# A change to a kernel

A Trainium2 kernel in raw Bass. Each change is traced through the code before it is run; then its result is given, and at the end why.

## The inputs

From the reference program:

~~~python
D_MODEL = 1024
BATCH = 1
SEQ = 512
DEPTH = 1
SSM_HEADS = 16
SSM_HEAD_DIM = 64
SSM_D_INNER = SSM_HEADS * SSM_HEAD_DIM
SSM_GROUPS = 2
SSM_STATE = 128
SSM_CONV_DIM = SSM_D_INNER + 2 * SSM_GROUPS * SSM_STATE
GDN_HEADS = 8
GDN_HEAD_K = 128
GDN_HEAD_V = 128
GDN_K_DIM = GDN_HEADS * GDN_HEAD_K
GDN_V_DIM = GDN_HEADS * GDN_HEAD_V
GDN_QKV_DIM = 2 * GDN_K_DIM + GDN_V_DIM
CONV_K = 4
CHUNK = 64
FFN_HIDDEN = -(-8 * D_MODEL // (3 * 256)) * 256
EPS = 1e-6
IN_SPLIT_SIZES = (SSM_D_INNER, SSM_CONV_DIM, SSM_HEADS,
                  GDN_QKV_DIM, GDN_V_DIM, GDN_HEADS, GDN_HEADS,
                  D_MODEL, D_MODEL)
IN_DIM = sum(IN_SPLIT_SIZES)
IN_SPLIT_IDX = tuple(int(i) for i in np.cumsum(IN_SPLIT_SIZES)[:-1])
_first_inputs = first_inputs
_narrow_inputs = first_inputs
HEAD_DIM = 64
RWKV_HEADS = 8
D_RWKV = RWKV_HEADS * HEAD_DIM
DECAY_LORA = 64
ICLR_LORA = 64
DECAY_SCALE = 0.606531
GN_EPS = 64e-5
ATT_HEADS = 8
D_ATT = ATT_HEADS * HEAD_DIM
def setup_inputs(seed=0):
    out = dict(first_inputs(seed))
    for name, value in second_inputs(seed + 1).items():
        if name != "x":
            out[name + "_2"] = value
    for name, value in third_inputs(seed + 2).items():
        if name != "x":
            out[name + "_3"] = value
    return out
def setup_inputs(seed=0):
    import zlib
    import numpy as np
    out = dict(_drawn_inputs(seed))
    spreads = {}
    factors = {'ssm_d': 3.338,
     'norm_w_2': 2.877,
     'w0_2': 3.382,
     'w_up_2': 3.684,
     'a0_2': 3.372,
     'a_up_2': 7.892,
     'k_k_2': 7.904,
     'r_k_2': 3.453,
     'gn_w_2': 6.388,
     'gn_b_2': 6.539,
     'q_gain_2': 8.0,
     'k_gain_2': 8.0,
     'w_b_out_2': 2.73,
     'ffn1_norm_3': 3.192,
     'mix_norm_3': 3.055,
     'a_ln_gain_3': 8.0,
     'a_ln_bias_3': 8.0,
     'a_b_s_3': 3.826,
     'b_q_norm_3': 6.55,
     'b_k_norm_3': 7.897,
     'b_lambda_q1_3': 64.0,
     'b_lambda_q2_3': 200.0,
     'b_lambda_k2_3': 8.0,
     'b_subln_3': 13.289,
     'ffn2_norm_3': 3.156}
    for name, (base, spread) in spreads.items():
        noise = np.random.default_rng([zlib.crc32(name.encode()), seed]).standard_normal(out[name].shape)
        drawn = base * np.exp(spread * noise) if base else spread * noise
        out[name] = __import__('jax').numpy.asarray(drawn.astype(out[name].dtype))
    for name, factor in factors.items():
        out[name] = (out[name] * factor).astype(out[name].dtype)
    return out
~~~

## The kernel

This version passes the check below. Parts that the changes do not touch are left out, as marked.

~~~python
import itertools
import math
from collections import namedtuple
import numpy as np
import concourse.bass as bass
from concourse import mybir
from contextlib import ExitStack
F32 = mybir.dt.float32
F32R = mybir.dt.float32r
I32 = mybir.dt.int32
ALU = mybir.AluOpType
ACT = mybir.ActivationFunctionType
AX = mybir.AxisListType
MUL, ADD, SUB, MAX, MIN = ALU.mult, ALU.add, ALU.subtract, ALU.max, ALU.min
# ... lines 15 to 18 left out
def constants():
# ... lines 20 to 44 left out
    inv = np.float32(500000.0) ** (-np.arange(0, 16, 2, dtype=np.float32) / np.float32(16))
    w = np.zeros((128, 1), np.float32)
    for b in (0, 8, 64, 72):
        w[b:b + 8, 0] = inv
    c["freq"] = w
    at, n = {}, 0
    for k, v in c.items():
        at[k] = (n, n + v.shape[1])
# ... lines 53 to 65 left out
WTS = {
# ... lines 67 to 69 left out
    "ada": (24, 8, 128), "pa": (17, 8, 128), "qkv2": (12, 8, 128), "gb": (4, 8, 128), "iq": (4, 8, 128),
# ... lines 71 to 79 left out
        self.sem, self.n, self.when, self.table = sem, 0, {}, None
    def begin(self):
        self.table, self.when, self.n = self.when if self.when else None, {}, 0
    def up(self, *event):
        self.n += 1
        if event:
            self.when[event] = self.n
        return self.sem, 1
    def now(self):
        return self.sem, self.n
    def at(self, *event):
        if self.table is None:
            return self.sem, 0
        return self.sem, self.table[event]
# ... lines 94 to 102 left out
    def wait_ge(self, sem, value):
        if value > self.had.get(id(sem), 0):
            self.had[id(sem)] = value
            if self.eng is not None:
                self.eng.wait_ge(sem, value)
class Dry:
    def it(self, *a, **kw):
        return self
    matmul = transpose = activation = tensor_tensor = tensor_scalar = scalar_tensor_tensor = it
    tensor_copy = reciprocal = tensor_tensor_scan = tensor_tensor_reduce = tensor_reduce = it
# ... lines 113 to 118 stand in the diff
    return ap.rearrange("p (a i) -> p a i", a=8)
NCN = constants()[0].shape[1]
CAT = constants()[1]
NW, NH, NT = 3, 4, 72
CH, AHEAD = 2, 2
SQ = (69, 70, 71)
# ... lines 125 to 152 left out
PART = dict(b_out=("a_out", (43, 44)), p_gdn=("p_ssm", YG[0:2]), b_proj=("a_proj", (66, 67)))
YD = tuple(range(34, 42))
GROUP = dict(b_out=4, b_out2=4, b_proj2=4)
# ... lines 156 to 161 left out
Inversion = namedtuple("Inversion", "U L d e p bx by bz levels")
Duo = namedtuple("Duo", "X Y Z nw w8 r k v lw a c kk m W sq mat tok inv z rs y g rr")
Attention = namedtuple("Attention", "X Y Z nw parts col name jv jq jk gains v q k e et o")
GS, RP, AS, INV = {}, {}, {}, {}
for h in range(8):
# ... lines 167 to 170 left out
    INV["g", h] = Inversion(U=s.kb, L=s.q, d=s.d, e=s.e, p=s.p, bx=s.X, by=s.Y, bz=s.Z, levels=3)
for p in range(4):
    b, xyz = (RS0, RS1)[p % 2], ((2, 3, 4), (5, 6, 7))[p % 2]
    RP[p] = Duo(*xyz, f"gw{p % 2}", r=b, k=b + 1, v=b + 2, lw=b + 3, a=b + 4, c=b + 5, kk=b + 6, m=b + 7, W=b + 8,
                 sq=b + 16, mat=((b + 9, b + 9, b + 3, b + 5), (b + 10, b + 10, b + 8, b + 16)),
                 tok=(b + 13, b + 14, b + 15), inv=(b + 11, b + 12), z=b + 4, rs=b + 1, y=b + 2, g=b + 3, rr=b + 5,
                 w8=f"w8{p % 2}")
    for hh in range(2):
        INV["r", p, hh] = Inversion(U=b + 9 + hh, L=b + (3, 13)[hh], d=b + (5, 14)[hh], e=b + (8, 15)[hh], p=b + 11 + hh, bx=xyz[0], by=xyz[1],
                               bz=xyz[2], levels=2)
# ... lines 181 to 189 left out
SMALL = dict(qk=1, nw=16, cs=8, mod=24, gc=8, hm=8, omu=17, al=24, iw=32, mx=8, lam=4, gm=24, gw0=32, gw1=32,
             nb0=4, nb1=4, w80=8, w81=8, aw0=64, aw1=64, ac0=4, ac1=4)
SMALL.update({k: PAT[k][1] - PAT[k][0] for k in HALVES})
NORM_OF = dict.fromkeys(("s_z", "s_xbc", "small", "g_qkv", "g_z", "gate_s", "gate_g"), 0)
NORM_OF.update(ff_in=1, f1g=4, f1u=4, in3=5, f2g=6, f2u=6)
NORM_OF.update(dict.fromkeys(("pa", "qkv2", "gb", "iq", "ik", "iw", "gm"), 3))
TAG = dict(p_ssm="yssm", p_gdn="ygdn", p_gdn2="ygdn2", w_out="m1", ff_dn="hid0", a_out="yr", b_out="yd", b_out2="yd2", w_o="m2", f1d="hid1", a_proj="yg",
# ... lines 197 to 220 left out
def IXN(qb, h):
    return 8 * (qb - 1) + h
def rm_bank(q, hh, i):
    return (q.X, q.Z)[hh] if i == 0 else ((q.X, q.Y), (q.Z, q.X), (q.Y, q.Z))[i - 1][hh]
SEG = {k: [[(x[0], float(x[1:])) for x in part.split("|")] for part in v.split()] for k, v in dict(
# ... lines 226 to 233 stand in the diff
    ry1="p.86 v.69", ry2a="s.61", ry2="p.89", ry2n="v2.4", ry3p="p.9", ry3="v2.9", rg="s.63", ixp="s.6", ixw="p.25 v.2",
    ixs="p.6 s.49 v.59", ixt="v1.4", ax="s.6", ap="s.6", av="p.44 s.6", an0="p.87", an1="s1.24", an2="v5.8", an2p="p.44",
    an3="s.6", sa="p.6 v1.46 s1.1", sb="v1.06", sc="p.27 s.44", sd="p.6", dg="s.6 v.69", do_="v.69", frq="p.44 v2.4", fr="p.44 v2.4",
    ft1="s.6 v.5", ft1s="s.63", ft1p="p.9", ft2="v4.1", ft2r="s.63", ft3="v1.44", fc1="p.9", fc2="v3.0", fc3="p.9", fc4="v.74", gv="s.6", gu="s.6", gvt="p.44 s1.13",
    gn="v1.33 s.81", gnn="v2.4", gn2="v1.4", gs="p.88 v1.38").items()}
HOP, SLACK, AHEAD_IN_CHAIN = 0.2, 0.3, 6
EVACUATE = ("conv", "sz", "hz", "gate", "branch", "part", "sh", "ax", "ap", "dg", "gv", "gu", "ixp", "ixw", "ixs", "gvt", "gs")
# ... lines 241 to 246 left out
AFTER = {
    "xd": lambda f: [("conv2", "xbc", f)] + [("cb", 0) if f == 0 else ("st", 0, 2) if f == 4 else ("xd", f - 1)],
    "bt": lambda g: [("conv2", "xbc", 8 + g), ("xd", 7) if g else ("sums", 3)],
    "cb": lambda g: [("conv2", "xbc", 10 + g), ("bt", g)] + ([("cm", 3, 1)] if g else []),
# ... lines 251 to 253 left out
    "che": lambda F, hh: [("ch", F, hh)], "cm": lambda F, hh: [("che", F, hh), ("cb", F // 4)],
    "sy": lambda F: [("cm", F, 0), ("cm", F, 1), ("sz", F), ("st", F // 4, 2)],
    "sn1": lambda g, f: [("sy", 4 * g + f)],
    "sn1p": lambda g, f: [("sn1", g, f), ("sn3", 3) if g else ("sums", 4)],
    "hq": lambda h: [("conv2", "qkv", 3 * h + 1)] + ([("ho2", h - 2)] if h >= 2 else [("hu", 0)] * h),
    "hn": lambda h: [("hqs", h)] + ([("branch", "p_ssm", 7, "gate_s", 7, M1[7], None)] if h >= 6 else []),
    "hnp": lambda h: [("hn", h)], "hg": lambda h: [("hq", h)], "hn2": lambda h: [("hnp", h)], "hb": lambda h: [("hn2", h)],
    "hu": lambda h: [("hb", h), ("hg", h)], "hk": lambda h: [("conv2", "qkv", 3 * h + 2), ("in_", 2, "g", h)],
    "hs1": lambda h, c: [("hs3", h, c - 1)], "hs2": lambda h, c: [("hs1", h, c) if c else ("hk", h)], "hs3": lambda h, c: [("hs2", h, c)],
    "ho": lambda h, c: [("hs3", h, c)], "hon": lambda h: [("ho", h, 3)], "hos": lambda h: [("hon", h)],
    "ho2": lambda h: [("hos", h), ("hz", h)] + ([("branch", "p_ssm", 7, "gate_s", 7, M1[7], None)] if h >= 4 else []),
    "i0": lambda *v: [("rm", v[1], 0) if v[0] == "r" else ("hu", v[1])],
    "il": lambda n, *v: ([("ix", n - 1) + v, ("ip", n - 1) + v] if n else [("i0",) + v]) + other("il", n, v),
    "ix": lambda n, *v: [("il", n) + v] + other("ix", n, v), "iu": lambda n, *v: [("in_", n) + v],
    "ip": lambda n, *v: [("il", n) + v] + ([("ip", n - 1) + v] if n else []) + other("ip", n, v),
    "it": lambda *v: [("ip", 2) + v], "iq": lambda n, *v: [("im", n - 1) + v if n else ("il", 2) + v],
    "im": lambda n, *v: [("iq", n) + v] * (n < 2) + [("in_", n - 1) + v if n else ("ip", 2) + v],
    "in_": lambda n, *v: [("im", n) + v, ("iu", n - 1) + v if n else ("it",) + v],
# ... lines 272 to 276 left out
    "s1": lambda p, c: [("s4", p, c - 1) if c else ("rz", p)], "s2": lambda p, c: [("s1", p, c)], "s4": lambda p, c: [("s2", p, c)],
    "s3": lambda p, c: [("s2", p, c)], "rg": lambda p: [("sh", 13 + p, RP[p].g)], "ry3p": lambda p: [("ry2n", p)],
    "ry3": lambda p: [("ry3p", p), ("rg", p)],
    "pair": lambda tag, k: {"yr": [("ry3", k), ("ixs", 3, 7)], "yd": [("do_", k)], "yd2": [("do_", k + 2)],
                              "ygdn": [("ho2", k), ("branch", "p_ssm", 7, "gate_s", 7, M1[7], None)]
# ... lines 282 to 284 left out
    "ixw": lambda: [("ixp", "iw", 0)], "ixs": lambda qb, h: [("ixp", "iq", 3), ("ixw",)],
# ... lines 286 to 289 left out
    "sa": lambda qb, *u: [("sc", m, qb - 1) + u for m in range(2 if u[0] == "d" else 1)] if qb else [("an3",) + u] + [("fr", u[1]), ("frq", u[1])] * (u[0] == "f"),
    "sb": lambda m, qb, *u: [("sa", qb) + u],
    "sc": lambda m, qb, *u: [("sb", m, qb) + u], "sd": lambda qb, *u: [("sc", m, qb) + u for m in range(2 if u[0] == "d" else 1)],
# ... lines 293 to 305 left out
def room(name, j):
    if name == "s_z":
        return [("sy", j - 1)] if j else []
    if name == "g_z":
        return [("hs3", j, 3)]
# ... lines 311 to 320 left out
    if name == "qkv2":
        return [("pair", "yr", j % 4 + 2)] if j % 4 < 2 else [("ry3", 2), ("ry3", 3), ("branch", "a_out", 7, "gm", 7, M2[7], None)]
# ... lines 323 to 339 left out
def merge(chains, *fills):
    out, end, n = [], {}, [0] * len(fills)
    left = [list(c) for c in chains]
    now = dict(p=0.0, v=0.0, s=0.0, g=0.0)
# ... lines 344 to 384 left out
        if pick is not None and (inside is None or pick[5][0] not in OPENERS):
# ... lines 386 to 390 left out
        when = now["p"]
# ... lines 392 to 404 left out
def inversion(v, levels):
    out = [("i0",) + v]
    for lev in range(3):
        out += [("il", lev) + v] + ([("ix", lev) + v] if lev < 2 else []) + [("ip", lev) + v]
    out += [("iq", 0) + v, ("it",) + v]
    for n in range(levels):
        out += [("im", n) + v] + ([("iu", n - 1) + v] if n else []) + ([("iq", n + 1) + v] if n + 1 < min(levels, 2) else []) + [("in_", n) + v]
    return out
def gdn_head(h):
    out = [("hq", h), ("hqs", h), ("hg", h), ("hn", h), ("hnp", h), ("hn2", h), ("hb", h), ("hu", h)]
    out += inversion(("g", h), 3) + [("hk", h)]
    for c in range(4):
        out += ([("hs1", h, c)] if c else []) + [("hs2", h, c), ("hs3", h, c), ("ho", h, c)]
    return out + [("hon", h), tiles("g_z", h, ("hz", h)), ("hos", h), ("ho2", h)]
def rwkv_pair(p):
# ... lines 420 to 422 left out
    out += [("rt", p, i) for i in range(3)] + [("rm", p, i) for i in (1, 2, 3)] + [("rz", p)]
# ... lines 424 to 429 left out
def dsa_job(f):
    u = ("d", f)
    out = attention(u)
    for qb in range(4):
        out += [("sa", qb) + u] + [(kind, m, qb) + u for kind in ("sb", "sc") for m in range(2)] + [("sd", qb) + u]
    return out + [("do_", f), ("pair", "yd", f) if f < 2 else ("pair", "yd2", f - 2)]
def diff_head(h):
    u = ("f", h)
    out = attention(u) + [("fr", h)]
    for qb in range(4):
        out += [("sa", qb) + u, ("sb", 0, qb) + u, ("sc", 0, qb) + u, ("sd", qb) + u]
# ... lines 441 to 444 left out
def residual(name, n):
    out = []
    norms = () if n is None else (2, 3) if n == 2 else (n,)
    for j in range(8):
# ... lines 449 to 451 left out
        for m in norms:
            out += [("sq", m, j)] + ([("acc", m, j)] if 1 <= j <= 6 else [])
# ... lines 454 to 474 left out
def gated(name, gname, g0, x, m=None, gates=True):
    out = []
    for j in range(8):
        if gates:
            out += tiles(gname, g0 + j, ("gate", gname, g0 + j, x[j]))
        out += tiles(name, j, ("branch", name, j, gname, g0 + j, x[j], m and m[j]))
    return out
def followed(name, gname, g0, x, m, tag):
    out = []
    for j in range(8):
        out += tiles(name, j, ("branch", name, j, gname, g0 + j, x[j], m[j])) + [("pair", tag, j - 2)] * (j > 1)
# ... lines 486 to 489 left out
def order():
# ... lines 491 to 524 left out
    ix = [("ixw",)] + [("ixs", qb, h) for qb in range(1, 4) for h in range(8)]
# ... lines 526 to 563 left out
def order_of_panels(steps):
    panel = [panel_of(s[1], s[2], CH * s[3]) for s in steps if first_of_panel(s)]
    out, loads, done, n = [], [], 0, 0
    for s in steps:
        if first_of_panel(s):
            while done < min(n + 1 + AHEAD, len(panel)):
                out.append(("split", done))
# ... lines 571 to 573 left out
        if s[0] == "splits":
            while done < s[1]:
                out.append(("split", done))
# ... lines 577 to 584 left out
    bank, before, had, pool, n = {}, {}, {}, (0, 1), 0
# ... lines 586 to 598 left out
def turns(steps):
    banks, had, out = dict(i0=("by",), il=("bx",), ix=("bz",), ip=("by",), it=("bx",), im=("bz",), in_=("bx",), iu=("by",)), {}, {}
    for s in steps:
        if s[0] in banks:
            v = s[1:] if s[0] in ("i0", "it") else s[2:]
# ... lines 604 to 616 left out
def build(nc, D, out):
    with ExitStack() as stack:
# ... lines 619 to 622 left out
        CN, PC, X = sbuf("CN", [128, NCN]), sbuf("PC", [128, NPC]), sbuf("X", [128, 8, 512])
# ... lines 624 to 630 left out
        bank = [stack.enter_context(nc.psum_tensor(f"bank{i}", [128, 512], F32))[:, :] for i in range(8)]
# ... lines 632 to 636 left out
        parts = dict(nw=sr[:, 0:8], gw0=sr[:, 8:24], gw1=sr[:, 24:40])
        def t(i):
            return tile[i]
# ... lines 640 to 655 left out
        s_l = {k: semaphore(f"s_load_{k}") for k in ("up", "gmlp", "diff")}
        STAGES = PN, NM, CV, SU, SS, IV, GD, BR, FF, RS, PR, AD, IX, RW, GM, DF, HF, AT = [
            Stage(semaphore, k) for k in ("panel", "norm", "conv", "sums", "ssm", "invert", "delta", "branch", "ffn", "residual",
                                          "pair", "ada", "index", "rwkv", "gmlp", "diff", "halves", "attention")]
        def free(name, j):
            of = {"s_xbc": CV.dve, "g_qkv": CV.dve, "small": SU.act, "s_z": SS.dve, "g_z": GD.dve, "gate_s": BR.act,
                  "gate_g": BR.act, "gm": BR.act, "pa": RW.dve, "ixw": IX.dve, "gb": AT.dve, "qkv2": AT.act, "gvt": GM.act,
                  "gsp": GM.dve, "ixs": IX.act, "iq": IX.act, "ik": IX.act, "iw": IX.act}
# ... lines 664 to 742 left out
        def tensor(e, w):
# ... lines 744 to 791 left out
            def transpose4(b, x):
                for m in range(4):
                    i = e.transpose(b[:, m * 128:m * 128 + 128], x[:, m * 128:m * 128 + 128], C("ident"))
                return i
            def quad(b, l, x):
                for m in range(4):
# ... lines 798 to 803 stand in the diff
                    w.wait_ge(*NM.dve.at("acc", n, 6))
                    token_sum(bank[NB[n]], t(SA[n][0]), 1, True, False).then_inc(*NM.pe.up("sum", n, 6))
                else:
                    w.wait_ge(*NM.act.at("sq", n, 7))
                    token_sum(bank[NB[n]], t(SA[n][2]), 1, False, True).then_inc(*NM.pe.up("sum", n, 7))
            def rmsp(n):
# ... lines 810 to 844 left out
            def cb(g):
                w.wait_ge(*CV.dve.at("out", "xbc", 10 + g))
                w.wait_ge(*SS.act.at("bt", g))
                quad(bank[5], t(XS[8 + g]), t(XS[10 + g])).then_inc(*SS.pe.up("cb", g))
# ... lines 849 to 861 left out
            def sy(F):
# ... lines 863 to 866 left out
                w.wait_ge(*SS.dve.at("cm", F, 0))
                w.wait_ge(*SS.dve.at("cm", F, 1))
                w.wait_ge(*SS.pool.at("cm", F, 1))
                for c in range(4):
                    s = slice(c * 128, c * 128 + 128)
                    for hh in range(2):
                        q = slice(64 * hh, 64 * hh + 64)
                        i = e.matmul(Y[q, s], v3(t(XD[F]))[:, c, q], t(S_CH[F % 2][hh][0])[:, s], start=True, stop=(c == 0))
                    for hh in range(2 if c else 0):
                        q = slice(64 * hh, 64 * hh + 64)
# ... lines 877 to 879 left out
            def sn1p(g, f):
                w.wait_ge(*SS.act.at("sq", g, f))
# ... lines 882 to 887 left out
            def corner(b, l, x, k):
                for m in range(4):
                    s = m * 128
                    i = e.matmul(b[0:64, s + 64:s + 128], l[k:k + 64, s:s + 64], x[k:k + 64, s + 64:s + 128], start=True, stop=True)
                return i
            def turn(*step):
                for (kind, *a), b in TURN.get(step, ()):
                    if kind in ("i0", "it"):
                        w.wait_ge(*IV.act.at("L" if kind == "i0" else "pt", tuple(a)))
                    else:
                        n, v = a[0], tuple(a[1:])
                        w.wait_ge(*(IV.act.at({"il": "e", "iu": "u"}[kind], v, n) if kind in ("il", "iu") else
                                    IV.dve.at({"ix": "d", "ip": "p", "im": "y", "in_": "m"}[kind], v, n)))
            def i0(*v):
                V_ = INV[v]
                for x in u_ready(v):
                    w.wait_ge(*x)
                turn("i0", *v)
                transpose4(bank[V_.by], t(V_.U)).then_inc(*IV.pe.up("L", v))
            def il(lev, *v):
                V_ = INV[v]
                w.wait_ge(*IV.dve.at("p0", v) if lev == 0 else IV.dve.at("d", v, lev - 1))
# ... lines 910 to 916 stand in the diff
                turn("ix", lev, *v)
                transpose4(bank[V_.bz], t(V_.e)).then_inc(*IV.pe.up("et", v, lev))
            def ip(lev, *v):
                V_ = INV[v]
# ... lines 921 to 927 stand in the diff
                turn("it", *v)
                transpose4(bank[V_.bx], t(V_.p)).then_inc(*IV.pe.up("pt", v))
            def im(n, *v):
                V_ = INV[v]
                if n < 2:
# ... lines 933 to 946 stand in the diff
                w.wait_ge(*IV.dve.at("m", v, n))
                turn("iu", n, *v)
                transpose4(bank[V_.by], t(V_.p)).then_inc(*IV.pe.up("u", v, n))
            def hq(h):
                q = GS[h]
# ... lines 952 to 969 left out
            def hu(h):
                q = GS[h]
                w.wait_ge(*GD.dve.at("kb", h))
                quad(bank[q.Z], t(q.k), t(q.kb)).then_inc(*GD.pe.up("bU", h))
                quad(bank[q.Y], t(q.k), t(q.q)).then_inc(*GD.pe.up("bQ", h))
            def hk(h):
# ... lines 976 to 979 left out
            def hs1(h, c):
                q = GS[h]
                s = slice(c * 128, c * 128 + 128)
                w.wait_ge(*GD.dve.at("S", h, c - 1))
                e.matmul(bank[(q.X, q.Y)[c % 2]][:, 0:128], t(q.k)[:, s], t(q.q)[:, 128 * (c % 2):128 * (c % 2) + 128],
                         start=True, stop=True).then_inc(*GD.pe.up("kS", h, c))
            def hs2(h, c):
# ... lines 987 to 992 stand in the diff
                q = GS[h]
                s = slice(c * 128, c * 128 + 128)
                vn = t(q.kb)[:, 128 + 128 * (c % 2):256 + 128 * (c % 2)]
                w.wait_ge(*GD.act.at("vn", h, c))
                if c < 3:
# ... lines 998 to 1022 left out
            def ixs(qb, h):
                W_ = 128 * (qb + 1)
                q = slice(64 * (h % 2), 64 * (h % 2) + 64)
                w.wait_ge(*IX.act.at("got", "iq", h // 2))
# ... lines 1027 to 1030 left out
            def ru(p):
# ... lines 1032 to 1036 left out
                for i in range(2):
                    g = slice(64 * i, 64 * i + 64)
                    j = e.matmul(bank[(q.X, q.Y)[i]], t(UPW)[g, p * 128:p * 128 + 128], t(WD)[g, :], start=True, stop=True)
                j.then_inc(*RW.pe.up("up", p))
            def r1p(p):
                q = RP[p]
                w.wait_ge(*RW.act.at("sqk", p))
                token_sum(bank[q.X], t(q.sq), 2, True, True).then_inc(*RW.pe.up("sum", p))
# ... lines 1045 to 1052 left out
            def rm(p, i):
# ... lines 1054 to 1067 left out
                for m in range(4):
                    s = slice(m * 128, m * 128 + 128)
                    for hh in range(2):
                        g = slice(64 * hh, 64 * hh + 64)
# ... lines 1072 to 1079 left out
            def s1(p, c):
                q = RP[p]
                tl, sc = c // 2, slice(c * 64, c * 64 + 64)
                g = slice(64 * (c % 2), 64 * (c % 2) + 64)
                Zc = t(q.z)[:, 128 * (c % 2):128 * (c % 2) + 128]
                b = bank[q.X]
                w.wait_ge(*(RW.dve.at("z", p, c - 1) if c else RW.pool.at("rs", p)))
# ... lines 1087 to 1090 left out
                e.matmul(b[g, 0:128], t(q.kk)[:, sc], Zc, start=True, stop=False)
                for hh in range(2):
                    cs = slice(64 * hh, 64 * hh + 64)
                    i = e.matmul(b[g, cs], t(q.mat[hh][2])[:, sc], v3(t(q.tok[0]))[:, tl, cs], start=False, stop=(hh == 1))
                i.then_inc(*RW.pe.up("s1", p, c))
            def s2(p, c):
                q = RP[p]
                sc = slice(c * 64, c * 64 + 64)
# ... lines 1099 to 1106 stand in the diff
                tl = c // 2
                g = slice(64 * (c % 2), 64 * (c % 2) + 64)
                w.wait_ge(*RW.dve.at("nu", p, c))
                e.matmul(bank[q.Y][:, 0:128], v3(t(q.tok[1]))[g, tl, :], v3(t(q.tok[0]))[g, tl, :], start=True, stop=False)
                e.matmul(bank[q.Y][:, 0:128], v3(t(q.tok[2]))[g, tl, :], t(q.rs)[g, 128:256], start=False,
                         stop=True).then_inc(*RW.pe.up("s4", p, c))
            def s3(p, c):
                q = RP[p]
                tl, sc = c // 2, slice(c * 64, c * 64 + 64)
# ... lines 1116 to 1118 left out
                e.matmul(Y[:, sc], Zc, t(q.r)[:, sc], start=True, stop=False)
                for hh in range(2):
                    hs = slice(64 * hh, 64 * hh + 64)
                    e.matmul(Y[hs, sc], v3(t(q.tok[0]))[:, tl, hs], t(q.mat[hh][3])[:, sc], start=False, stop=False)
                for hh in range(2):
                    hs = slice(64 * hh, 64 * hh + 64)
                    i = e.matmul(Y[hs, sc], t(q.rs)[:, 128 + 64 * hh:192 + 64 * hh], t(q.mat[hh][1])[:, sc], start=False,
# ... lines 1126 to 1131 left out
            def ry2(p):
                q = RP[p]
                w.wait_ge(*RW.act.at("sqy", p))
                token_sum(bank[q.Y], t(q.sq), 2, True, True).then_inc(*RW.pe.up("ysum", p))
# ... lines 1136 to 1158 left out
            def sa(qb, *u):
# ... lines 1160 to 1168 left out
                for m in range(2):
                    hs = slice(64 * m, 64 * m + 64)
# ... lines 1171 to 1173 left out
            def sc(m, qb, *u):
# ... lines 1175 to 1180 left out
            def sd(qb, *u):
                q = AS[u]
                heads = ((0, slice(0, 64)), (1, slice(64, 128))) if u[0] == "d" else ((0, slice(0, 128)),)
# ... lines 1184 to 1212 left out
            def ft1p(h):
                q = AS["f", h]
                w.wait_ge(*DF.act.at("sq", h))
                e.matmul(bank[q.Y], C("ones"), t(q.e[0]), start=True, stop=True).then_inc(*DF.pe.up("sum", h))
            def fc1(h):
                q = AS["f", h]
                w.wait_ge(*DF.act.at("sq", h))
# ... lines 1220 to 1224 left out
            do = dict(dense=dense, nsum=nsum, rmsp=rmsp, scaled=scaled, sums=sums, xd=xd, bt=bt, cb=cb, st=st, ch=ch, sy=sy,
                      sn1p=sn1p, sn2p=sn2p, i0=i0, il=il, ix=ix, ip=ip, it=it, im=im, in_=in_, iu=iu, hq=hq, hnp=hnp, hg=hg,
                      hb=hb, hu=hu, hk=hk, hs1=hs1, hs2=hs2, hs3=hs3, hos=hos, ada2=ada2, ixw=ixw, ixs=ixs, ru=ru, r1p=r1p,
                      r2p=r2p, r3p=r3p, rm=rm, rt=rt, s1=s1, s2=s2, s4=s4, s3=s3, ry1=ry1, ry2=ry2, ry3p=ry3p, av=av,
                      an0=an0, an2p=an2p, sa=sa, sc=sc, sd=sd, gvt=gvt, gs=gs, frq=frq, fr=fr, ft1p=ft1p, fc1=fc1, fc3=fc3)
            for kind, *a in ORDER:
                if kind in do:
                    do[kind](*a)
        def vector(e, w):
# ... lines 1234 to 1253 left out
            def newton_parts(g, x, xc, y, v, hi, lo, part=None, limit=None):
# ... lines 1255 to 1280 left out
                e.tensor_tensor(lo, y, hi.bitcast(F32), SUB).then_inc(*g.up())
            def acc(n, k):
                w.wait_ge(*NM.act.at("sq", n, k))
# ... lines 1284 to 1306 left out
            def h(n, k):
# ... lines 1308 to 1316 left out
                if k and (k % 2 or n == 3):
                    w.wait_ge(*NM.act.at("hi", n, k - 1))
                    if n == 3:
                        e.scalar_tensor_tensor(out=r(2 * k - 1), in0=t(SQ[(k - 1) % 3]), scalar=small["mod"][:, k - 1:k],
                                               in1=r(2 * k - 2).bitcast(F32), op0=ADD, op1=SUB).then_inc(*NM.dve.up("lo", n, k - 1))
                    else:
                        e.tensor_tensor(r(2 * k - 1), t(SQ[(k - 1) % 3]), r(2 * k - 2).bitcast(F32),
                                        SUB).then_inc(*NM.dve.up("lo", n, k - 1))
            def xg(n, k):
                w.wait_ge(*NM.act.at("hi", n, k))
                e.scalar_tensor_tensor(out=r(2 * k + 1), in0=X[:, k, :], scalar=gain(n, k), in1=r(2 * k).bitcast(F32), op0=MUL,
                                       op1=SUB).then_inc(*NM.dve.up("lo", n, k))
# ... lines 1329 to 1332 left out
            def pair(tag, k):
                src, hi, lo = PAIR[tag]
                w.wait_ge(*PR.act.at("hi", tag, k))
                e.tensor_tensor(r(lo[k]), t(src[k]), r(hi[k]).bitcast(F32), SUB).then_inc(*PR.dve.up("lo", tag, k))
# ... lines 1337 to 1382 left out
            def sums(n):
# ... lines 1384 to 1398 left out
                if n == 2:
# ... lines 1400 to 1402 left out
                    after(e.tensor_scalar(u, u, 1.0, None, SUB))
# ... lines 1404 to 1414 left out
                if n == 3:
# ... lines 1416 to 1419 left out
                    e.tensor_tensor(end[:, :, 0:24], v24(bank[6][:, 0:96]), tm[:, :, 0:24], SUB).then_inc(*SU.dve.up("end"))
                if n == 4:
# ... lines 1422 to 1424 left out
                    after(e.tensor_tensor(r(K_CUM)[64:128], bank[4][0:64], r(K_CUM)[0:64].bitcast(F32), SUB), "rows")
# ... lines 1426 to 1471 left out
            def cm(F, hh):
# ... lines 1473 to 1475 left out
                e.tensor_tensor(m_, m_, t(S_CB), MUL).then_inc(*SS.dve.up("cm", F, hh))
# ... lines 1477 to 1495 left out
            def sn3(F):
                x = t(XS[F])
                w.wait_ge(*SS.pe.at("r", F // 4))
                w.wait_ge(*SS.act.at("sq", F // 4, F % 4))
                e.scalar_tensor_tensor(out=x, in0=x, scalar=P("ssm_norm_w", F), in1=bank[4], op0=MUL,
                                       op1=MUL).then_inc(*SS.dve.up("yn", F))
            def i0(*v):
                V_ = INV[v]
                w.wait_ge(*IV.act.at("L", v))
                e.tensor_tensor(v3(t(V_.e)), v3(t(V_.L)), C("l16").unsqueeze(1).broadcast_to([128, 4, 128]),
                                MUL).then_inc(*IV.dve.up("e0", v))
                w.wait_ge(*IV.pool.at("d", v))
                e.tensor_tensor(v3(t(V_.p)), C("ident").unsqueeze(1).broadcast_to([128, 4, 128]), v3(t(V_.d)),
                                SUB).then_inc(*IV.dve.up("p0", v))
            def ix(lev, *v):
                V_ = INV[v]
                w.wait_ge(*IV.pe.at("et", v, lev))
                e.tensor_copy(t(V_.d), bank[V_.bz]).then_inc(*IV.dve.up("d", v, lev))
            def ip(lev, *v):
                V_ = INV[v]
                w.wait_ge(*IV.pe.at("p", v, lev))
                e.tensor_tensor(t(V_.p), t(V_.p), bank[V_.by], ADD).then_inc(*IV.dve.up("p", v, lev))
            def im(n, *v):
                V_ = INV[v]
                w.wait_ge(*IV.pe.at("y", v, n))
                if n == 2:
                    e.tensor_copy(upper(t(V_.e)), upper(bank[V_.bz])).then_inc(*IV.dve.up("y", v, n))
                    return
                e.tensor_copy(t(V_.e), bank[V_.bz]).then_inc(*IV.dve.up("y", v, n))
            def in_(n, *v):
# ... lines 1526 to 1532 stand in the diff
                q = GS[h]
                n = small[q.nw]
                w.wait_ge(*GD.act.at("sqk", h))
                e.tensor_reduce(n[:, 0:4], v3(t(q.e)), AX.X, ADD).then_inc(*GD.dve.up())
                w.wait_ge(*GD.act.at("sqq", h))
# ... lines 1538 to 1550 left out
            def hg(h):
                q = GS[h]
                w.wait_ge(*GD.pe.at("bG", h))
                e.tensor_tensor(v3(t(q.dec)), v3(bank[q.X]), kcols(K_TM)[:, :, 16 + h:17 + h].broadcast_to([128, 4, 128]),
                                SUB).then_inc(*GD.dve.up())
# ... lines 1556 to 1565 left out
            def hu(h):
# ... lines 1567 to 1569 left out
                e.tensor_tensor(t(q.kb), bank[q.Z], t(q.dec), MUL).then_inc(*GD.dve.up("U", h))
                w.wait_ge(*GD.pe.at("bQ", h))
                e.tensor_tensor(t(q.dec), t(q.dec), bank[q.Y], MUL).then_inc(*GD.dve.up("qk", h))
            def hk(h):
# ... lines 1574 to 1588 left out
            def hs1(h, c):
                q = GS[h]
                s = slice(c * 128, c * 128 + 128)
# ... lines 1592 to 1596 left out
            def hs3(h, c):
# ... lines 1598 to 1609 left out
                    e.tensor_copy(Sn, b).then_inc(*GD.dve.up("S", h, c))
            def hon(h):
# ... lines 1612 to 1651 left out
            def branch(name, j, gname, gj, x, m):
# ... lines 1653 to 1752 left out
            def r3(p):
# ... lines 1754 to 1756 left out
                e.tensor_scalar(m, a, 1.0, half("k_a", p), SUB, MUL).then_inc(*RW.dve.up())
# ... lines 1758 to 1768 left out
            def r4(p):
# ... lines 1770 to 1774 left out
                e.tensor_tensor(lw, c, lw, SUB).then_inc(*RW.dve.up("lw", p))
# ... lines 1776 to 1793 left out
            def s2(p, c):
# ... lines 1795 to 1799 left out
                e.tensor_scalar(t(q.rs)[g, 128:256], bank[q.X][g, 128:256], -1.0, None, MUL).then_inc(*RW.dve.up("nu", p, c))
# ... lines 1801 to 1962 left out
            def lam():
# ... lines 1964 to 1971 left out
                e.tensor_tensor(c[:, 2:3], c[:, 1:2], c[:, 0:1], SUB).then_inc(*DF.dve.up())
                w.wait_ge(*DF.dve.now())
                e.tensor_scalar(c[:, 2:3], c[:, 2:3], LAM_INIT, None, SUB).then_inc(*DF.dve.up("lam"))
# ... lines 1975 to 2028 left out
            do = dict(acc=acc, rms2=rms2, rms=rms, h=h, xg=xg, xscale=xscale, pair=pair, ffg=ffg, ffs=ffs, ffu=ffu, res=res,
                      conv=conv, conv2=conv2, sums=sums, xd=xd, st0=st0, st=st, ch=ch, cb=cb, cm=cm, sz=sz, sy=sy, sn2=sn2,
                      sn3=sn3, i0=i0, ix=ix, ip=ip, im=im, in_=in_, hn=hn, hg=hg, hb=hb, hu=hu, hk=hk, hs1=hs1, hs3=hs3,
                      hon=hon, ho2=ho2, hz=hz, part=part, branch=branch, ada0=ada0, ada=ada, ada3=ada3, halves=halves,
# ... lines 2033 to 2038 left out
        def scalar(e, w):
            def split(q):
# ... lines 2041 to 2047 left out
            def sq(n, k):
# ... lines 2049 to 2051 left out
                e.activation(t(SA[n][1 + k % 2 if k else 0]), X[:, k, :], ACT.Square,
                             scale=P("final_norm_w", k) if n == 3 else 1.0).then_inc(*NM.act.up("sq", n, k))
# ... lines 2054 to 2140 left out
            def sn1(g, f):
                w.wait_ge(*SS.dve.at("y", 4 * g + f))
                e.activation(t(YP[0][4 * g + f]), t(XS[4 * g + f]), ACT.Square).then_inc(*SS.act.up("sq", g, f))
            def i0(*v):
                V_ = INV[v]
                w.wait_ge(*IV.pe.at("L", v))
                e.activation(t(V_.L), bank[V_.by], ACT.Copy).then_inc(*IV.act.up("L", v))
            def il(lev, *v):
                V_ = INV[v]
                w.wait_ge(*IV.pe.at("sq", v, lev))
                e.activation(t(V_.e), bank[V_.bx], ACT.Copy).then_inc(*IV.act.up("e", v, lev))
            def it(*v):
                V_ = INV[v]
                w.wait_ge(*IV.pe.at("pt", v))
                e.activation(t(V_.U), bank[V_.bx], ACT.Copy).then_inc(*IV.act.up("pt", v))
            def iu(n, *v):
                V_ = INV[v]
                w.wait_ge(*IV.pe.at("u", v, n))
                e.activation(t(V_.U), bank[V_.by], ACT.Copy).then_inc(*IV.act.up("u", v, n))
# ... lines 2160 to 2174 left out
            def hs2(h, c):
# ... lines 2176 to 2179 left out
            def ho(h, c):
# ... lines 2181 to 2233 left out
            def r1(p):
                q = RP[p]
                w.wait_ge(*RW.dve.at("kk0", p))
                e.activation(t(q.sq), t(q.kk), ACT.Square).then_inc(*RW.act.up("sqk", p))
# ... lines 2238 to 2249 left out
            def s1(p, c):
                q = RP[p]
                g = slice(64 * (c % 2), 64 * (c % 2) + 64)
                w.wait_ge(*RW.pe.at("s1", p, c))
                w.wait_ge(*RW.pool.at("rs", p))
                e.activation(t(q.rs)[g, 0:128], bank[q.X][g, 0:128], ACT.Copy).then_inc(*RW.act.up("rs", p, c))
# ... lines 2256 to 2259 left out
            def ry2a(p):
                q = RP[p]
                w.wait_ge(*RW.dve.at("y1", p))
                e.activation(t(q.sq), t(q.y), ACT.Square).then_inc(*RW.act.up("sqy", p))
# ... lines 2264 to 2306 left out
            def sc(m, qb, *u):
# ... lines 2308 to 2358 left out
            def ft1s(h):
                q = AS["f", h]
                w.wait_ge(*DF.dve.at("oc", h))
                e.activation(t(q.e[0]), t(q.e[0]), ACT.Square, scale=2.0 ** -32).then_inc(*DF.act.up("sq", h))
# ... lines 2363 to 2366 left out
            do = dict(split=split, sq=sq, h=h, rb=rb, xg=xg, pair=pair, ffg=ffg, conv=conv, conv2=conv2, sums=sums, bt=bt,
                      che=che, sz=sz, sn1=sn1, i0=i0, il=il, it=it, iu=iu, hqs=hqs, hn2=hn2, hg=hg, hs2=hs2, ho=ho, hz=hz,
                      gate=gate, ada0=ada0, ixp=ixp, ixs=ixs, sh=sh, wd=wd, ru=ru, r1=r1, r4=r4, rt=rt, s1=s1, ry1a=ry1a,
                      ry2a=ry2a, rg=rg, ax=ax, av=av, ap=ap, an1=an1, an3=an3, sa=sa, sc=sc, dg=dg, gv=gv, gvt=gvt, gn=gn,
                      gu=gu, rope=rope, lam=lam, ft1=ft1, ft1s=ft1s, ft2r=ft2r)
            for kind, *a in ORDER:
                if kind in do:
                    do[kind](*a)
        def gpsimd(e, w):
            def split(q):
# ... lines 2377 to 2380 left out
                e.tensor_tensor(R[q % NH][:, 1024:1024 + n], W[p % NW][:, 0:n], R[q % NH][:, 0:n].bitcast(F32),
                                SUB).then_inc(*PN.pool.up("lo", key))
            def h(n, k):
                if n != 3 and k and k % 2 == 0:
                    w.wait_ge(*NM.act.at("hi", n, k - 1))
                    e.tensor_tensor(r(2 * k - 1), t(SQ[(k - 1) % 3]), r(2 * k - 2).bitcast(F32),
                                    SUB).then_inc(*NM.pool.up("lo", n, k - 1))
            def cm(F, hh):
# ... lines 2389 to 2391 left out
                e.tensor_tensor(c_, c_, t(XS[10 + F // 4]), MUL).then_inc(*SS.pool.up("cm", F, hh))
            def i0(*v):
                V_ = INV[v]
                w.wait_ge(s_c2, 16)
                for x in u_ready(v):
                    w.wait_ge(*x)
                e.tensor_tensor(v3(t(V_.d)), v3(t(V_.U)), C("u16").unsqueeze(1).broadcast_to([128, 4, 128]),
                                MUL).then_inc(*IV.pool.up("d", v))
            def iq(n, *v):
                V_ = INV[v]
# ... lines 2402 to 2407 stand in the diff
                    w.wait_ge(*BR.dve.at("got", name, j))
                    e.tensor_tensor(t(m), t(m), t(x), ADD).then_inc(*BR.pool.up("m", name, j))
            def mask0():
                w.wait_ge(*NM.dve.at("y", 3))
                e.memset(t(MASK[0])[:, 0:128], 0.0).then_inc(*IX.pool.up())
                w.wait_ge(*IX.pool.now())
                e.memset(t(MASK[0])[0:64, 64:128], NEG).then_inc(*IX.pool.up("mask"))
            def rz(p):
                q = RP[p]
# ... lines 2417 to 2423 stand in the diff
        def sync(e, w):
            sent = [0]
            def fetch(upto):
                while sent[0] < min(upto, len(PANELS)):
                    p = sent[0]
                    name, j, k0, k1 = PANELS[p]
# ... lines 2430 to 2438 left out
            def split(q):
# ... lines 2440 to 2467 left out
            do = dict(split=split, ada=ada, begin=begin, store=store, load=load)
            for kind, *a in ORDER:
                if kind in do:
                    do[kind](*a)
# ... lines 2472 to 2501 left out
def layout(I):
# ... lines 2503 to 2519 left out
    A["iq"] = lay(w[:, 4224:4736])
# ... lines 2521 to 2538 left out
    up = np.zeros((128, 2, 512), np.float32)
# ... lines 2540 to 2546 left out
    two = np.tile
# ... lines 2548 to 2576 left out
~~~

## The check

Each version is built for the chip and then run in the instruction-level simulator with its race detector on. The run must end, and the outputs must be finite and agree with the reference within bounds. A version can fail by a data race, a semaphore race, a deadlock, NaN or inf, wrong values, a read of memory that it has not written, or a refusal by the build. The simulator fills memory that was never written with NaN and refuses most reads of bytes that still belong to an earlier tile. The race detector takes semaphore waits and drains, with what follows from them, as order. Queue order serves between TensorE's matmuls and transposes, except in the row-tile case below; on another engine it does not order a compute instruction's write after an earlier compute instruction's read, whatever the distance. It also counts as data races, when nothing orders them, two engines on one PSUM bank and 32-partition quadrant, reads included; two matmuls from different row tiles of one tiling mode into one bank and quadrant; and two Pool instructions in which different Q7 cores both read or both write the same 16 partitions, the cores being counted from each operand's start partition. A wait on an engine's compute instruction covers its earlier compute instructions. Most reads of SBUF or PSUM bytes last written under another tensor's name are refused, padding included.

## Change 1, to the kernel above

~~~diff
--- before.py
+++ after.py
@@ -113,6 +113,8 @@
     max = match_replace = memset = dma_start = then_inc = it
 def upper(ap):
     return ap[0:64, :].rearrange("p (t i) -> p t i", t=4)[:, :, 64:128]
+def lower(ap):
+    return ap[64:128, :].rearrange("p (t i) -> p t i", t=4)[:, :, 0:64]
 def v3(ap):
     return ap.rearrange("p (t i) -> p t i", t=4)
 def by_head(ap):
@@ -226,8 +228,8 @@
     dense="p1.36|s.25|g.58", sums="p.4 v1.0 s.4", xd="p.44 v.72", bt="p.44 s.6", cb="p.89 v.69", st0="v1.0", st="p.85 v1.3",
     ch="p.25 v.69", che="s1.75", cm="v.75|g1.2", sz="s.6 v.69", sy="p1.2 v1.6", sn1="s.62", sn1p="p.89", sn2="v2.7", sn2p="p.47", sn3="v.74",
     pair="s.63 v.77", hq="p.87", hqs="s1.23", hn="v6.2", hnp="p.44", hn2="s.6", hg="p.25 v1.4 s1.2", hb="p.25 v1.7",
-    hu="p1.78 v1.4", i0="p.44 s.6 v1.7", il="p.89 s.6", ix="p.44 v.69", iu="p.44 s.6", ip="p.89 v.69", it="p.44 s.6", iq="g1.3", im="p.89 v.69",
-    in_="p.89 v.69", hk="p.44 v2.4", hs1="p.24 v.35", hs2="p.24 s.28", hs3="p.5 v.33", ho="s.47", hon="v4.9",
+    hu="p1.78 v1.4", i0="p.44 s.6 v1.7", il="p.48 s.6", ix="p.44 v.69", iu="p.44 s.6", ip="p.48 v.69", it="p.44 s.6", iq="g1.3", im="p.48 v.69",
+    in_="p.48 v.69", hk="p.44 v2.4", hs1="p.24 v.35", hs2="p.24 s.28", hs3="p.5 v.33", ho="s.47", hon="v4.9",
     hos="p.44", ho2="v.85", hz="s.6 v.69", conv="s.6 v2.3", conv2="s.63 v.69", gate="s.6", branch="v1.05", part="v1.4", sh="s.6 v.74", wd="s.63",
     ru="p.53 s1.38", r1="v3.1 s.63", r1p="p.89", r2="v2.4", r2p="p.9", r3="v2.0", r3p="p.86", r3b="v1.3", r4="v4.3|s1.9",
     rm="p.95 v1.4", rt="p.44 s.6", rz="g.6", s1="p.45 s.27", s2="p.33 v.29", s4="p.45 v1.05", s3="p.55", ry1a="s.6",
@@ -798,6 +800,12 @@
                     s = slice(m * 128, m * 128 + 128)
                     i = e.matmul(b[:, s], l[:, s], x[:, s], start=True, stop=True)
                 return i
+            def blocks64(b, l, x):
+                for m in range(4):
+                    for k in (0, 64):
+                        g, s = slice(k, k + 64), slice(m * 128 + k, m * 128 + k + 64)
+                        i = e.matmul(b[g, s], l[g, s], x[g, s], start=True, stop=True)
+                return i
             def nsum(n, k):
                 w.wait_ge(s_c, 16)
                 if k == 6:
@@ -910,7 +918,7 @@
                 if lev:
                     w.wait_ge(*IV.act.at("e", v, lev - 1))
                 turn("il", lev, *v)
-                quad(bank[V_.bx], t(V_.d), t(V_.e)).then_inc(*IV.pe.up("sq", v, lev))
+                blocks64(bank[V_.bx], t(V_.d), t(V_.e)).then_inc(*IV.pe.up("sq", v, lev))
             def ix(lev, *v):
                 V_ = INV[v]
                 w.wait_ge(*IV.act.at("e", v, lev))
@@ -921,7 +929,7 @@
                 w.wait_ge(*IV.act.at("e", v, lev))
                 w.wait_ge(*(IV.dve.at("p", v, lev - 1) if lev else IV.dve.at("p0", v)))
                 turn("ip", lev, *v)
-                quad(bank[V_.by], t(V_.e), t(V_.p)).then_inc(*IV.pe.up("p", v, lev))
+                blocks64(bank[V_.by], t(V_.e), t(V_.p)).then_inc(*IV.pe.up("p", v, lev))
             def it(*v):
                 V_ = INV[v]
                 w.wait_ge(*IV.dve.at("p", v, 2))
@@ -933,14 +941,14 @@
                     w.wait_ge(*IV.pool.at("q", v, n))
                 w.wait_ge(*(IV.dve.at("m", v, n - 1) if n else IV.dve.at("p", v, 2)))
                 turn("im", n, *v)
-                i = corner(bank[V_.bz], t(V_.L), t(V_.p), 64) if n == 2 else quad(bank[V_.bz], t(V_.d), t(V_.p))
+                i = corner(bank[V_.bz], t(V_.L), t(V_.p), 64) if n == 2 else blocks64(bank[V_.bz], t(V_.d), t(V_.p))
                 i.then_inc(*IV.pe.up("y", v, n))
             def in_(n, *v):
                 V_ = INV[v]
                 w.wait_ge(*IV.dve.at("y", v, n))
                 w.wait_ge(*(IV.act.at("u", v, n - 1) if n else IV.act.at("pt", v)))
                 turn("in_", n, *v)
-                i = corner(bank[V_.bx], t(V_.U), t(V_.e), 0) if n == 2 else quad(bank[V_.bx], t(V_.U), t(V_.e))
+                i = corner(bank[V_.bx], t(V_.U), t(V_.e), 0) if n == 2 else blocks64(bank[V_.bx], t(V_.U), t(V_.e))
                 i.then_inc(*IV.pe.up("m", v, n))
             def iu(n, *v):
                 V_ = INV[v]
@@ -987,6 +995,7 @@
                 q = GS[h]
                 s = slice(c * 128, c * 128 + 128)
                 w.wait_ge(*(GD.dve.at("rv", h, c) if c else GD.dve.at("vb", h)))
+                w.wait_ge(*IV.pool.at("zero", ("g", h)))
                 e.matmul(bank[(q.X, q.Y)[c % 2]][:, 128:256], t(q.p)[:, s], t(q.kb)[:, 0:128] if c else t(q.e)[:, s],
                          start=True, stop=True).then_inc(*GD.pe.up("vn", h, c))
             def hs3(h, c):
@@ -1099,8 +1108,8 @@
                 g = slice(64 * (c % 2), 64 * (c % 2) + 64)
                 w.wait_ge(*RW.act.at("rs", p, c))
                 for hh in range(2):
-                    i = e.matmul(bank[q.X][g, 128 + 64 * hh:192 + 64 * hh], t(q.inv[hh])[:, sc],
-                                 t(q.rs)[:, 64 * hh:64 * hh + 64], start=True, stop=True)
+                    i = e.matmul(bank[q.X][g, 128 + 64 * hh:192 + 64 * hh], t(q.inv[hh])[g, sc],
+                                 t(q.rs)[g, 64 * hh:64 * hh + 64], start=True, stop=True)
                 i.then_inc(*RW.pe.up("s2", p, c))
             def s4(p, c):
                 q = RP[p]
@@ -1526,7 +1535,7 @@
                 V_ = INV[v]
                 w.wait_ge(*IV.pe.at("m", v, n))
                 if n == 2:
-                    e.tensor_tensor(upper(t(V_.p)), upper(t(V_.p)), upper(bank[V_.bx]), SUB).then_inc(*IV.dve.up("m", v, n))
+                    e.tensor_scalar(upper(t(V_.p)), upper(bank[V_.bx]), -1.0, None, MUL).then_inc(*IV.dve.up("m", v, n))
                     return
                 e.tensor_tensor(t(V_.p), t(V_.p), bank[V_.bx], SUB).then_inc(*IV.dve.up("m", v, n))
             def hn(h):
@@ -2402,6 +2411,11 @@
                 w.wait_ge(*(IV.pe.at("y", v, n - 1) if n else IV.pe.at("sq", v, 2)))
                 e.tensor_tensor(v3(t(V_.d)), v3(t(V_.L)), C(f"q{16 << n}").unsqueeze(1).broadcast_to([128, 4, 128]),
                                 MUL).then_inc(*IV.pool.up("q", v, n))
+            def im(n, *v):
+                V_ = INV[v]
+                if n == 2:
+                    w.wait_ge(*IV.pe.at("u", v, 1))
+                    e.memset(lower(t(V_.p)), 0.0).then_inc(*IV.pool.up("zero", v))
             def branch(name, j, gname, gj, x, m):
                 if name in ("b_proj2", "b_out2"):
                     w.wait_ge(*BR.dve.at("part", name[:-1], j))
@@ -2417,7 +2431,7 @@
                 w.wait_ge(*RW.dve.at("mat", p, 1, 3))
                 e.memset(t(q.z), 0.0).then_inc(*RW.pool.up("z", p))
                 e.memset(t(q.rs), 0.0).then_inc(*RW.pool.up("rs", p))
-            do = dict(split=split, h=h, cm=cm, i0=i0, iq=iq, branch=branch, mask0=mask0, rz=rz)
+            do = dict(split=split, h=h, cm=cm, i0=i0, iq=iq, im=im, branch=branch, mask0=mask0, rz=rz)
             for kind, *a in ORDER:
                 if kind in do:
                     do[kind](*a)
~~~

### Trace

1. The diff, hunk by hunk.
- `lower`: partitions 64:128, columns 0:64 of each of the four 128-column blocks.
- `SEG`: the cost of `il`, `ip`, `im`, `in_` drops from `p.89` to `p.48`; this feeds `merge`, so `ORDER` may change.
- `blocks64`: eight matmuls, `b[g, s], l[g, s], x[g, s]`, only the two diagonal 64×64 blocks of each 128 block.
- `il` (bank `bx`), `ip` (bank `by`), `im` for n<2 (bank `bz`), `in_` for n<2 (bank `bx`): `quad` becomes `blocks64`.
- `hs2`: new wait on `IV.pool.at("zero", ("g", h))`.
- `s2`: operands cut from all partitions to `g`.
- Vector `in_`, n=2: `upper(p) = -upper(bank[bx])` replaces `upper(p) - upper(bank[bx])`.
- Pool `im`, n=2: memset of `lower(t(V_.p))` after `IV.pe.at("u", v, 1)`, event `"zero"`; registered in `do`.

2. `blocks64` by hand.
- m=0, k=0: partitions 0:64, columns 0:64. m=0, k=64: partitions 64:128, columns 64:128.
- m=1: columns 128:192 on 0:64, columns 192:256 on 64:128.
- m=3, k=64: partitions 64:128, columns 448:512, inside the 512 columns.
K=64, M=64, N=64. Both SBUF operands start at the same partition, 0 or 64, and the output starts there too. The Trainium skill, "TensorE: Matmul & The Clock Gate", allows tile positions at 0/32/64/96 taken from these start partitions, so the operands are legal.

3. Do the two row tiles collide in PSUM? k=0 is row tile 0 and writes quadrants 0 and 1; k=64 is row tile 64 and writes quadrants 2 and 3. The check counts different row tiles only in one bank and quadrant, and these are disjoint. The single increment on the last matmul covers the earlier seven, since the same page says matmuls start and end in program order. Each matmul is `start=True, stop=True`, so cleared written-bits disturb no group inside these calls.

4. What do the evacuations read? They are unchanged and take the whole bank:
- `e.activation(t(V_.e), bank[V_.bx], ACT.Copy)` in scalar `il`;
- `t(V_.p) + bank[V_.by]` in vector `ip`;
- `e.tensor_copy(t(V_.e), bank[V_.bz])` in vector `im`;
- `t(V_.p) - bank[V_.bx]` in vector `in_`.
The off-diagonal blocks are no longer written by the step, so these reads take whatever the bank held. Could that be never-written PSUM? For `("g", h)`, `bx, by, bz` are `s.X, s.Y, s.Z`. `hu` writes `Z` and `Y` whole with `quad`. Vector `hg` reads `v3(bank[q.X])` whole in the passing version, so `X` was fully written before `il`. For the RWKV pairs the banks are (2,3,4) and (5,6,7); `ru` writes `X` whole by a matmul, `i0` writes `by` with `transpose4`, `ix` writes `bz` with `transpose4` before `im`. Each bank has one name, `bank{i}`. No uninitialised read shows in the printed lines; the `rm` writes are left out.

5. Does the stale content reach a diagonal block? One head, in order:
- `i0`: `by` = Uᵀ, whole. `e0 = L*l16`, `d = U*u16`, `p0 = ident - d`, all clean.
- `il` 0: reads the diagonal blocks of `d`, `e`. `e` gets junk off the diagonal.
- `ix` 0: `transpose4` of `e`; a transpose maps off-diagonal blocks to off-diagonal blocks, so the junk in `d` stays there.
- `ip` 0..2: reads `e[g,s]`, `p[g,s]` only. `p` off the diagonal gains Uᵀ's off-diagonal three times.
- `it`, `iu`: transposes of `p` into `U`, junk again off the diagonal.
- `im`, `in_` for n=0,1: diagonal blocks only. `L` is never overwritten by these steps in a GDN head.
The masks `l16`, `u16`, `q16`, `q32` are defined in left-out lines. The passing n=2 step treats the 64 level separately through `corner`, which fits masks that vanish outside the 64-blocks, so the diagonal results equal the old ones. The junk is sums of a few earlier matmul results: `hg` and, scaled by `dec`, `hu` for GDN, `rm` for RWKV, whose lines are left out. Nothing printed makes it non-finite.

6. The n=2 step. `im`: `corner(bz, L, p, 64)` reads `L[64:128, s:s+64]`, intact, and `p[64:128, s+64:s+128]`, the lower-right diagonal block. `in_`: `corner(bx, U, e, 0)` reads `U[0:64, s:s+64]`, diagonal, and `e[0:64, s+64:s+128]`, freshly written by `tensor_copy(upper(e), upper(bank[bz]))`. Before the change `upper(p)` was zero at this point, as a block-diagonal product, so `0 - bank` equals `-1.0 * bank`. The overwrite discards the junk in `upper(p)`.

7. The memset of `lower(p)` against other accesses of those bytes.
- Vector `in_` 1 writes all of `p`. TensorE `iu` 1 waits `IV.dve.at("m", v, 1)`, reads all of `p`, raises `"u", v, 1`. Pool waits on that, so both the write and the read precede the memset.
- TensorE `im` 2 reads partitions 64:128 at columns `s+64:s+128`; the memset covers `s:s+64`. Disjoint bytes.
- Vector `in_` 2 writes partitions 0:64 only.
- `hs2` reads `t(q.p)[:, s]` whole and now waits for `"zero"`. After that `p` is diagonal blocks, new upper block, zero lower block, as before. `hk` is left out.

8. Can the new wait cycle? `inversion` with levels=3 emits `("im", 2), ("iu", 1), ("in_", 2)`. Pool's `im` 2 therefore waits on an event of a later step in `ORDER`. TensorE issues `im` 2 (needs `"m", v, 1`), then `iu` 1 (needs the same and `turn("iu")`, which waits on scalar or vector events of earlier steps). If a step of another chain lands between them and TensorE waits there on Pool, for example `im` 0 of another head needing `"q"`, a cycle needs that Pool instruction to sit behind the blocked memset, hence its step also lies between `im` 2 and `iu` 1. Both `iq` and its `im` would have to fall in that gap. `iu` 1 depends in `AFTER` only on `in_` 1, already placed, so the gap is likely short. Weight splits are the larger exposure: Pool `split` feeds `dense`, and fills go where TensorE would idle, with splits placed `AHEAD = 2` panels early. `merge` is mostly left out, so this stays open as a possibility. The passing `iq` 1 follows `im` 0 and has no such inversion.

9. Pool neighbours. The memset starts at partition 64 of `p`. Other Pool writes go to `d`, `z`, `rs`, masks and split buffers. Two memsets on the same `p` tile (heads two apart, if sets alternate) use the same start partition and cores, and are chained through `"zero"`, `hs2` and the later head's steps. `"zero"` is raised for every GDN head since `levels=3`; RWKV has `levels=2`, never runs it, and `hs2` is GDN only.

10. `s2`. For c=0: `inv[0:64, 0:64]`; c=1: `inv[64:128, 64:128]`; c=7: `inv[64:128, 448:512]`. All are diagonal blocks, so the junk in the RWKV `p` is skipped. `rs[g, ...]` is what scalar `s1` wrote for chunk c under `RW.act.at("rs", p, c)`. Even c uses row tile 0 into quadrants 0,1, odd c row tile 64 into quadrants 2,3; both `hh` share a row tile. The old product multiplied the other half by zero blocks, so the value is kept.

11. Weighing. No printed line gives a certain fault: the junk is confined to off-diagonal blocks and is either skipped, overwritten or zeroed. Possible faults, in rank: a cycle through the Pool wait on a later step, an ordering exposed by the changed `SEG` costs, non-finite stale PSUM. The riskiest new access is the memset of `lower(t(V_.p))`, closed on one side by `w.wait_ge(*IV.pe.at("u", v, 1))` and on the other by the `"zero"` wait in `hs2`. The forecast is a pass.

Verdict before the run: it passes the check (chance of passing: 66 in 100).

### Result

The version failed with a data race.

~~~text
RaceCondition: Serialization hazard (Pool instruction with Q7 core 4 writing SBUF partitions 64-79 then Pool instruction with Q7 core 0 writing SBUF partitions 64-79): the earlier instruction is Pool instruction #66 and engine Pool is only synchronized with Pool instructions through #65 when the current instruction issues; two Q7 cores both reading, or both writing, the same 16 SBUF partitions at the same time can corrupt data and hang the Pool engine (seen on trn2 hardware). Make the Pool engine wait for the earlier instruction's completion before it issues the current one.
Earlier instruction:
I-26149 :  PL TensorTensor wait:S[panel_act]>=37 out=[dt.float32r@R0_set+1024:[[2048, 128], [1, 1024]]] in=[dt.float32@W0_set:[[1024, 128], [1, 1024]], dt.float32@R0_set:[[2048, 128], [1, 1024]]] op=AluOpType.subtract  update:S[panel_pool]++1
Current instruction:
I-26151 :  PL Memset wait:S[invert_pe]>=24 out=[dt.float32@t51_100_set+32768:[[512, 64], [128, 4], [1, 64]]] mode=Const constant=0  update:S[invert_pool]++1
~~~

## Trying a fix

The message pairs Pool instruction #66, the weight split I-26149, with the memset I-26151. The split covers 128 partitions from 0, so core 4 writes 64-79. `e.memset(lower(t(V_.p)), 0.0)`, the line that sets off the fault, starts at partition 64, so core 0 writes 64-79. Its wait, `invert_pe>=24`, orders it after TensorE only; Pool is synchronised through #65. The next Pool instruction starting at 0 would meet the memset in the same way. Step 9 compared neighbours by tile, not by core. A repair must zero `lower(p)` after `iu` 1's read without this mapping change. Pool waits would be needed on both sides of the memset. Vector has no such cores, and its `in_` 2 already waits for TensorE `"m"`, 2, behind `iu` 1, so the memset moves there.

~~~diff
--- before.py
+++ after.py
@@ -996,5 +996,5 @@
                 s = slice(c * 128, c * 128 + 128)
                 w.wait_ge(*(GD.dve.at("rv", h, c) if c else GD.dve.at("vb", h)))
-                w.wait_ge(*IV.pool.at("zero", ("g", h)))
+                w.wait_ge(*IV.dve.at("zero", ("g", h)))
                 e.matmul(bank[(q.X, q.Y)[c % 2]][:, 128:256], t(q.p)[:, s], t(q.kb)[:, 0:128] if c else t(q.e)[:, s],
                          start=True, stop=True).then_inc(*GD.pe.up("vn", h, c))
@@ -1536,4 +1536,5 @@
                 w.wait_ge(*IV.pe.at("m", v, n))
                 if n == 2:
+                    e.memset(lower(t(V_.p)), 0.0).then_inc(*IV.dve.up("zero", v))
                     e.tensor_scalar(upper(t(V_.p)), upper(bank[V_.bx]), -1.0, None, MUL).then_inc(*IV.dve.up("m", v, n))
                     return
@@ -2412,9 +2413,4 @@
                 e.tensor_tensor(v3(t(V_.d)), v3(t(V_.L)), C(f"q{16 << n}").unsqueeze(1).broadcast_to([128, 4, 128]),
                                 MUL).then_inc(*IV.pool.up("q", v, n))
-            def im(n, *v):
-                V_ = INV[v]
-                if n == 2:
-                    w.wait_ge(*IV.pe.at("u", v, 1))
-                    e.memset(lower(t(V_.p)), 0.0).then_inc(*IV.pool.up("zero", v))
             def branch(name, j, gname, gj, x, m):
                 if name in ("b_proj2", "b_out2"):
@@ -2432,5 +2428,5 @@
                 e.memset(t(q.z), 0.0).then_inc(*RW.pool.up("z", p))
                 e.memset(t(q.rs), 0.0).then_inc(*RW.pool.up("rs", p))
-            do = dict(split=split, h=h, cm=cm, i0=i0, iq=iq, im=im, branch=branch, mask0=mask0, rz=rz)
+            do = dict(split=split, h=h, cm=cm, i0=i0, iq=iq, branch=branch, mask0=mask0, rz=rz)
             for kind, *a in ORDER:
                 if kind in do:
~~~

Every printed Pool instruction again starts at partition 0, so each core keeps its 16 partitions. On Vector the memset follows TensorE `iu` 1 through the wait on `"m"`, 2, and `hs2` waits for `"zero"`. The Pool wait on a later step goes too. Each GDN head adds one counted Vector increment. The main risk is a fault that the first one hid: the stale bank contents, the changed order, or a left-out reader. A pass is more likely than not. Chance of passing: 80 in 100.

The patched version passed the check.

The run confirms that the race is gone and that no fault hid behind it in the check; the patched version was not run on a chip. The patch cures the fault and gives up only the zeroing on Pool: Vector now does it before the write that raises `"m"`, 2. The cause's "not by core" is too strong: step 9 names "the same start partition and cores" for two memsets. "Every printed Pool instruction" guesses at `cm`, whose `c_` is left out. "After TensorE only" is too narrow: through TensorE's and Vector's waits, `"u", v, 1` also follows Pool's `iq` 1 of the same head, though not the split. "A repair must" is too strict: the memset could stay on Pool with the waits on both sides that the next sentence names, and it could also come between `in_` 1's write and `iu` 1's read if waits order it there, since `in_` 2 reads only diagonal blocks of `U`.

## Why change 1 failed

The rule that decides the case comes from the check: Q7 cores are counted from each operand's start partition, and the hazard goes by partition, whatever the tensor. Before the change the Pool operands whose start is printed began at partition 0, so each core kept its own 16 partitions.

The message states harm on trn2 hardware: corruption and a Pool hang. The Trainium skill, "GPSIMD Engine Reference", agrees that consecutive Pool instructions are no barrier between cores.

The trace in hindsight. Step 9 went wrong. It noted "The memset starts at partition 64 of `p`", then listed "Other Pool writes go to `d`, `z`, `rs`, masks and split buffers" and compared cores only between two memsets, as if different tensors could not conflict. The memset has no wait on `PN.pool` or `IV.pool.now()`. The same count of cores holds against Pool's `i0` or `iq` of another head as neighbour. The list in step 9 is also incomplete: Pool's `h`, `cm` and `branch` write other tiles.

Step 11 therefore called the memset "closed" on byte order alone, and its list of possible faults leaves this race out. Step 8's cycle did not show before the race, and the patched version does not test it: its memset waits in `in_` 2 for TensorE's `"m"`, 2, and no longer in `im` 2 for a later step. Step 8's last sentence is right: `iq` 1 is listed after `im` 0 and waits on its event. The arithmetic of steps 2, 6 and 10 holds.

To carry over. When a change adds or moves a Pool instruction, or changes where its operands start, count the Q7 cores from each operand's start partition and compare them with the other Pool instructions that no wait separates from it, whatever tensors they touch. Where two different cores both read or both write the same 16 partitions, the later instruction must be ordered after the earlier one's completion, or the start partition, the partitions covered or the engine must change.
